# A change to a kernel

A Trainium2 kernel in Tile for eight cores. Each change is traced through the code before it is run; then its result is given, and at the end why.

## The inputs

From the reference program:

~~~python
D_MODEL = 1024
BATCH = 1
SEQ = 512
DEPTH = 2
GRID_W = 64
CTX_LEN = 256
HEAD_DIM = 64
NA_HEADS = 6
NA_WIN_R = 8
NA_WIN_C = 16
SG_GROUPS = 4
SG_CHUNK = 128
GQA_Q_HEADS = 6
GQA_KV_HEADS = 2
Q_BLOCK = 128
ROPE_THETA = 10000.0
D_A = NA_HEADS * HEAD_DIM
D_B = SG_GROUPS * HEAD_DIM
D_C = GQA_Q_HEADS * HEAD_DIM
D_MIX = D_A + D_B + D_C
D_KV_C = GQA_KV_HEADS * HEAD_DIM
IN_SIZES = (D_A, D_A, D_A, 2 * D_B, D_C, D_KV_C, D_KV_C)
D_IN = 3 * D_A + 2 * D_B + D_C + 2 * D_KV_C
D_FF = int(math.ceil(8 * D_MODEL / 3 / 256)) * 256
N_MOD = 6
ALPHA = (2 * DEPTH) ** 0.25
BETA = (8 * DEPTH) ** -0.25
LN_EPS = 1e-6
kernel_name = "hybrid_na_sgmlp_gqa_deepnorm_prefix"
_drawn_inputs = setup_float32
def setup_float32(seed: int = 0) -> dict:
    key = jax.random.key(0)
    ks = jax.random.split(key, 24)
    n = jax.random.normal
    f = jnp.float32
    return {
        "x": n(ks[0], (BATCH, SEQ, D_MODEL), f),
        "c": n(ks[1], (BATCH, D_MODEL), f),
        "ctx": n(ks[2], (BATCH, CTX_LEN, D_MODEL), f),
        "c_ctx": n(ks[3], (D_MODEL,), f),
        "w_mod": n(ks[4], (DEPTH, D_MODEL, N_MOD * D_MODEL), f) * (0.5 * D_MODEL ** -0.5),
        "b_mod": n(ks[5], (DEPTH, N_MOD * D_MODEL), f) * 0.02,
        "w_in": n(ks[6], (DEPTH, D_MODEL, D_IN), f) * D_MODEL ** -0.5,
        "rpb": n(ks[7], (DEPTH, NA_HEADS, 2 * NA_WIN_R - 1, 2 * NA_WIN_C - 1), f) * 0.02,
        "w_s": n(ks[8], (DEPTH, SG_GROUPS, SG_CHUNK, SG_CHUNK), f) * SG_CHUNK ** -0.5,
        "b_s": n(ks[9], (DEPTH, SG_GROUPS, SG_CHUNK), f) * 0.02,
        "g_sgu": 1.0 + 0.02 * n(ks[10], (DEPTH, D_B), f),
        "g_q": 1.0 + 0.02 * n(ks[11], (DEPTH, HEAD_DIM), f),
        "g_k": 1.0 + 0.02 * n(ks[12], (DEPTH, HEAD_DIM), f),
        "g_out": 1.0 + 0.02 * n(ks[13], (DEPTH, D_MIX), f),
        "w_o": n(ks[14], (DEPTH, D_MIX, D_MODEL), f) * (D_MIX ** -0.5 * BETA),
        "ln1_g": 1.0 + 0.02 * n(ks[15], (DEPTH, D_MODEL), f),
        "ln1_b": 0.02 * n(ks[16], (DEPTH, D_MODEL), f),
        "w_ffn_in": n(ks[17], (DEPTH, D_MODEL, 2 * D_FF), f) * D_MODEL ** -0.5,
        "w_ffn_out": n(ks[18], (DEPTH, D_FF, D_MODEL), f) * (D_FF ** -0.5 * BETA),
        "ln2_g": 1.0 + 0.02 * n(ks[19], (DEPTH, D_MODEL), f),
        "ln2_b": 0.02 * n(ks[20], (DEPTH, D_MODEL), f),
    }
def setup_float32(seed=0):
    import zlib
    import numpy as np
    out = dict(_drawn_inputs(seed))
    spreads = {}
    factors = {'b_mod': 3.26, 'rpb': 8.0, 'b_s': 8.0, 'g_sgu': 8.0, 'g_q': 8.0, 'g_k': 8.0, 'g_out': 8.0}
    for name, (base, spread) in spreads.items():
        noise = np.random.default_rng([zlib.crc32(name.encode()), seed]).standard_normal(out[name].shape)
        drawn = base * np.exp(spread * noise) if base else spread * noise
        out[name] = jnp.asarray(drawn.astype(out[name].dtype))
    for name, factor in factors.items():
        out[name] = (out[name] * factor).astype(out[name].dtype)
    return out
def setup_inputs():
    return {k: jnp.asarray(v).astype(jnp.bfloat16) for k, v in setup_float32(0).items()}
~~~

## The kernel

This version passes the check below. Parts that the changes do not touch are left out, as marked.

~~~python
import contextlib
import numpy as np
import concourse.bass as bass
from concourse import mybir
BF = mybir.dt.bfloat16
H = mybir.dt.float16
F32 = mybir.dt.float32
ALU = mybir.AluOpType
ACT = mybir.ActivationFunctionType
AX = mybir.AxisListType
G8 = [list(range(8))]
EPS = 1e-6
ALPHA = 4 ** 0.25
NEG = -1.0e30
NL = 2
DFF = 2816
FS = DFF // 8
FT = (128, 128, 96)
SYNC = mybir.DependencyInfo(mybir.DependencyClass.Sync, mybir.DependencyReason.DATA)
def input_shard_spec():
    allc = ("core_a", "core_b", "hbm")
    return {"x": (None, allc, None), "ctx": (None, allc, None), "w_ffn_out": (None, allc, None)}
def np_bf16(a):
    import ml_dtypes
    return np.ascontiguousarray(a.astype(ml_dtypes.bfloat16))
def const_tables():
    J = np.zeros((62, 128, 2), np.float32)
# ... lines 28 to 41 left out
    C = np.zeros((8, 96, 2, 2, 16), np.float32)
    S = np.zeros((8, 96, 2, 2, 16), np.float32)
# ... lines 44 to 47 left out
    CS = np.stack([C.reshape(8, 96, 64), S.reshape(8, 96, 64)], 2)
    return J, mask, np.ascontiguousarray(CS)
def kernel(tc, ins, outs):
# ... lines 51 to 53 left out
    V, A, P, D = nc.vector, nc.scalar, nc.gpsimd, nc.sync
# ... lines 55 to 71 left out
    ):
        def bank2(name):
            return psS.tile([128, 2, 512], F32, tag="S", name=name)
        def bank1(name, dt=F32):
            return psB.tile([128, 512 if dt == F32 else 1024], dt, tag="B", name=name)
# ... lines 77 to 92 left out
        def after(dma, trig):
            tc.add_manual_dep(dma.ins, trig.ins.name, SYNC, reason="weights stream behind the exchange")
        ident = cst.tile([128, 128], BF, name="ident")
        crow = cst.tile([16, 128], BF, name="crow")
        A.dma_start(out=crow[0:8, :], in_=ins["c"][0].rearrange("(k p) -> k p", p=128))
        A.dma_start(out=crow[8:16, :], in_=ins["c_ctx"].rearrange("(k p) -> k p", p=128))
        xtok = act.tile([96, 1024], BF, name="xtok", tag="big", bufs=5)
# ... lines 100 to 104 left out
        def load_wm(l, j):
            t = wts.tile([128, 8, 256], BF, name=f"wm{l}{j}", tag="wm", bufs=2)
            wm[l, j] = t
            return D.dma_start(
                out=t[:],
                in_=ins["w_mod"][l, :, bass.ds(pid * 256 + j * 2048, 256)].rearrange("(k p) c -> p k c", p=128))
        load_wm(0, 0)
        brow = [cst.tile([2, 128], BF, name="brow0"), cst.tile([10, 128], BF, name="brow1")]
        def load_brow(l):
            ds = []
            for j in range(3):
                lj = l * 3 + j
                dst = brow[0][:] if lj == 0 else brow[1][2 * lj - 2:2 * lj, :]
                if lj:
                    ds.append(D.dma_start(out=dst, in_=ins["b_mod"][l, bass.ds(pid * 256 + j * 2048, 256)].rearrange(
                        "(t p) -> t p", p=128)))
            return ds
        D.dma_start(out=brow[0][:], in_=ins["b_mod"][0, bass.ds(pid * 256, 256)].rearrange("(t p) -> t p", p=128))
        win = {}
        def load_win(l, pieces):
            if l not in win:
                win[l] = wts.tile([128, 8, 2304], BF, name=f"win{l}", tag="win")
            wv = ins["w_in"][l].rearrange("(k p) n -> p k n", p=128)
            return [D.dma_start(out=win[l][:, :, a:b], in_=wv[:, :, a:b]) for a, b in pieces]
# ... lines 129 to 131 left out
        Jt = cst.tile([62, 128, 2], BF, name="Jt")
        maskt = cst.tile([128, 64], BF, name="maskt")
        rr = cst.tile([24, NL, 62], BF, name="rr")
        def load_rr(l, e=D, pid=pid):
            return [e.dma_start(out=rr[pr * 8:(pr + 1) * 8, l, :].rearrange("i (h d) -> i h d", h=2),
                                in_=ins["rpb"][l, 2 * pr:2 * pr + 2, bass.ds(7 - pid, 8), :].rearrange("h i d -> i h d"))
                    for pr in range(3)]
        load_rr(0, P, nc.gpsimd.partition_id())
        CSt = cst.tile([96, 2, 64], F32, name="CSt")
        D.dma_start(out=CSt[:], in_=CS_d[bass.ds(pid, 1), :, :, :].rearrange("a p s f -> (a p) s f"))
        gqk = cst.tile([96, 2, NL, 64], BF, name="gqk")
        gsg = cst.tile([96, NL, 256], BF, name="gsg")
# ... lines 144 to 147 left out
        wsr = cst.tile([96, NL, 4, 128], BF, name="wsr")
        bsr = cst.tile([96, NL, 4], BF, name="bsr")
        vrow = cst.tile([80, 128], BF, name="vrow")
        identh = cst.tile([128, 128], H, name="identh")
        V.tensor_copy(identh[:], ident[:])
        ones = cst.tile([128, 128], BF, name="ones")
        V.memset(ones[:], 1.0 / 1024)
        pidt = cst.tile([128, 1], BF, name="pidt")
        V.tensor_copy(pidt[:], ones[:, bass.ds(pidv, 1)])
        epsc = cst.tile([128, 1], F32, name="epsc")
        V.memset(epsc[:], EPS)
        wz = cst.tile([128, 256], BF, name="wz")
        V.memset(wz[:], 0.0)
        def warm(bank, n):
            for _ in range(2 * n):
                mm(bank[:, 0:256], lhsT=ident[:], rhs=wz[:], start=True, stop=True)
        th = wk.tile([16, 2, 128], F32, tag="fa", bufs=2, name="th")
        csil = cst.tile([16, 128], H, name="csil")
        def sigmoid(dst, src, tmp, scale=1.0):
            A.activation(tmp, src, ACT.Exp, scale=-scale)
            A.activation(tmp, tmp, ACT.Ln, bias=1.0)
            A.activation(dst, tmp, ACT.Exp, scale=-1.0)
# ... lines 170 to 175 left out
        scT = cst.tile([128, 2, 8], H, name="scT")
        V.tensor_copy(scT[:].rearrange("p v k -> p (v k)"), pt[:, 0:16])
        bcol = cst.tile([128, 12], F32, name="bcol")
        def bias_cols(i):
            n = (2, 10)[i]
            pb = bank1(f"pb{i}", BF)
            tp(pb[:, 0:n], brow[i][:], ident[0:n, 0:n])
            V.tensor_copy(bcol[:, 2 * i:2 * i + n], pb[:, 0:n])
        bst = wk.tile([96, 2, 6], F32, tag="bst0", name="bst0")
        for i in range(2):
            V.bn_stats(bst[:, i, :], xtok[:, i * 512:(i + 1) * 512])
        bag = wk.tile([96, 4], F32, tag="bag0", name="bag0")
# ... lines 188 to 190 left out
        def mod_cols(blocks, rcv):
            for bi, (l, j) in enumerate(blocks):
                m = cst.tile([128, 2, 2, 8], F32, name=f"mv{l}{j}")
                src = rcv[:, :, bi * 4:(bi + 1) * 4].rearrange("p r (t v) -> p r t v", v=2)
                for half in range(2):
                    for v in range(2):
                        plus1 = 1.0 if (j, half) in ((0, 1), (2, 0)) else 0.0
                        V.tensor_scalar(m[:, half, v, :].rearrange("p (r t) -> p r t", t=2),
                                        src[:, half * 4:half * 4 + 4, :, v], plus1, None, op0=ALU.add)
                modg[l, j] = m
        def mod_blocks(name, blocks, defer=False):
# ... lines 202 to 209 left out
            snd = cst.tile([128, nb * 2, 2], F32, name=f"ms{name}")
# ... lines 211 to 214 left out
            rcv = cst.tile([128, 8, nb * 4], F32, name=f"mr{name}")
# ... lines 216 to 221 left out
        def mraw(l, which, v):
            return modg[l, which // 2][:, which % 2, v, :]
        def mcol(l, which, v, n):
            return modg[l, which // 2][:, which % 2, v, :].unsqueeze(2).to_broadcast([128, 8, n])
# ... lines 226 to 229 left out
        after(D.dma_start(out=win[0][:, 0:4, 1664:2048], in_=wv0[:, 0:4, 1664:2048]), ready_a)
        p2 = (pid % 2) * 64
        p4 = (pid % 4) * 32
        def load_small(l):
            ds = []
            ds.append(D.dma_start(out=wsr[0:64, l], in_=ins["w_s"][l, :, bass.ds(p2, 64), :].rearrange("g p q -> p g q")))
            ds.append(D.dma_start(out=wsr[64:96, l],
                                  in_=ins["w_s"][l, :, bass.ds(p4, 32), :].rearrange("g p q -> p g q")))
            with nc.allow_non_contiguous_dma(reason="small bias load"):
                ds.append(D.dma_start(out=bsr[0:64, l], in_=ins["b_s"][l, :, bass.ds(p2, 64)].rearrange("g p -> p g")))
                ds.append(D.dma_start(out=bsr[64:96, l], in_=ins["b_s"][l, :, bass.ds(p4, 32)].rearrange("g p -> p g")))
            return ds
        def load_vrow():
            return [D.dma_start(out=vrow[i * 16:(i + 1) * 16, :], in_=ins[nm].rearrange("l (k p) -> (l k) p", p=128))
                    for i, nm in enumerate(("g_out", "ln1_g", "ln1_b", "ln2_g", "ln2_b"))]
        def ln_gen(u, n, name, box, bank=None, tg="", fine=False):
            sq = wk.tile([128, 8, n], BF, tag=f"sq{n}{tg}", name=f"sq{name}")
# ... lines 247 to 254 left out
            m2 = wk.tile([128, n], F32, tag=f"m2{n}{tg}", name=f"m2{name}")
            A.activation(m2[:], sv[:, 0, :], ACT.Square)
            mb = wk.tile([128, n], H, tag=f"mb{n}{tg}", name=f"mb{name}")
            V.tensor_copy(mb[:], sv[:, 0, :])
            va = wk.tile([128, n], F32, tag=f"va{n}{tg}", name=f"va{name}")
            V.tensor_tensor(va[:], sv[:, 1, :], m2[:], op=ALU.subtract)
            V.tensor_scalar(va[:], va[:], 0.0, None, op0=ALU.max)
            rs = wk.tile([128, n], H, tag=f"rs{n}{tg}", name=f"rs{name}")
            A.activation(va[:], va[:], ACT.Ln, bias=epsc[:])
            A.activation(rs[:], va[:], ACT.Exp, scale=-0.5)
            d = wk.tile([128, 8, n], H, tag=f"lnd{n}{tg}", name=f"d{name}")
# ... lines 266 to 270 left out
        def postsum_gen(xin, ypsum, gE, n, name, box, bank=None, tg="", fine=False):
            u = wk.tile([128, 8, n], H, tag=f"u{n}{tg}", name=f"u{name}")
            for (k0, k1, yv) in ypsum:
                tmp = wk.tile([128, 8, n], H, tag=f"pn{n}{tg}", name=f"pn{name}{k0}")
                V.tensor_tensor(tmp[:, k0:k1], yv, gE[:, k0:k1], op=ALU.mult)
                V.scalar_tensor_tensor(u[:, k0:k1], xin[:, k0:k1, :], ALPHA, tmp[:, k0:k1], op0=ALU.mult, op1=ALU.add)
            yield from ln_gen(u[:], n, name, box, bank, tg, fine)
        exv = {}
        def expand(key, col):
            t = cst.tile([128, 8, 32], H, name=f"ex{key}".replace("(", "").replace(")", "").replace(", ", "_").replace("'", ""),
                         tag=f"ex{key[0]}{key[2]}")
            P.tensor_copy(t[:], col.unsqueeze(2).to_broadcast([128, 8, 32]))
            exv[key] = t
        def expand_ln(l, which):
            for j, nm in ((2 * which + 1, "g"), (2 * which + 2, "b")):
                expand((f"ln{which}{nm}", l, 0), vcol[:, j, l, :])
        def expand_mod(l, sc, sh, v):
            expand((f"m{sc}", l, v), mraw(l, sc, v))
            expand((f"m{sh}", l, v), mraw(l, sh, v))
        def affine(dst, src, sk, bk):
            V.tensor_tensor(src, src, exv[sk][:], op=ALU.mult)
            V.tensor_tensor(dst, src, exv[bk][:], op=ALU.add)
        def twonorm_gen(xdst, xin, ypsum, gE, n, ig, l, scE, shE, hdsts, name, bank=None, tg="", fine=False):
            box = []
            yield from postsum_gen(xin, ypsum, gE, n, name, box, bank, tg, fine)
            affine(xdst, box[0], (f"ln{ig // 2}g", l, 0), (f"ln{ig // 2}b", l, 0))
            if hdsts is not None:
                yield from ln_gen(xdst, n, f"h{name}", box, bank, tg, fine)
                affine(hdsts, box[1], scE, shE)
        def step(g):
            return next(g, StopIteration) is not StopIteration
        def fast(g):
            with tc.high_priority():
                return step(g)
        def lazy(g):
            while step(g):
                pass
        def drain(*gs):
            for g in gs:
                while fast(g):
                    pass
        biasb, wsx, wsc = [], [], []
        def bias_setup(l):
            pr_ = bank1(f"prr{l}", BF)
            tp(pr_[0:62, 0:24], rr[:, l, :], ident[0:24, 0:24])
            rT = cst.tile([62, 24], BF, name=f"rT{l}")
            V.tensor_copy(rT[:], pr_[0:62, 0:24])
            yield
            bb = cst.tile([128, 3, 8, 64], BF, name=f"bias{l}", tag="bias")
# ... lines 320 to 337 left out
        h = act.tile([128, 8, 96], H, tag="h", bufs=2, name="h0")
        A.activation(bag[:, 2:3], bag[:, 1:2], ACT.Ln, bias=epsc[0:96])
        A.activation(bag[:, 3:4], bag[:, 2:3], ACT.Exp, scale=-0.5)
        xh0 = act.tile([96, 1024], H, tag="big", bufs=5, name="xh0")
        V.tensor_scalar(xh0[:], xtok[:], bag[:, 0:1], bag[:, 3:4], op0=ALU.subtract, op1=ALU.mult)
        pxh = bank1("pxh", H)
        warm(bank1("pwm"), 1)
        for k in range(8):
            tp(pxh[:, k * 96:(k + 1) * 96], xh0[:, k * 128:(k + 1) * 128], identh[0:96, 0:96])
# ... lines 347 to 349 left out
        xT = act.tile([128, 8, 96], H, tag="xT", bufs=2, name="xT0")
        xhT = wk.tile([128, 8, 96], H, tag="rB", bufs=2, name="xhT0")
# ... lines 352 to 364 left out
        def rope_tables(l, e):
            rc = cst.tile([96, 8, 64], F32, name=f"rc{l}")
            rsn = cst.tile([96, 8, 64], F32, name=f"rsn{l}")
            ropeC.append(rc)
            ropeS.append(rsn)
            for i, (a, b) in ((1, (6, 8)), (0, (0, 6))):
                g8 = cst.tile([96, 2, 64], F32, name=f"g8{l}{i}", tag="g8", bufs=2)
# ... lines 372 to 381 left out
        bdx = act.tile([128, 6, 128], H, name="bdx")
        bdc = act.tile([128, 3, 2, 64], H, name="bdc")
        P.memset(bdx[:], 0.0)
        P.memset(bdc[:], 0.0)
        pc = [act.tile([128, 8, 96], H, name=f"pc{i}") for i in range(3)]
# ... lines 387 to 389 left out
        def drain_ret(g):
            while True:
                try:
                    next(g)
                except StopIteration as e:
                    return e.value
        def project_kv(*a):
            return drain_ret(kv_gen(*a))
        def kv_gen(l, p0, p1, name, gate=None, nw=0):
# ... lines 399 to 401 left out
            if l not in gk:
                gk[l] = act.tile([128, 8, 4, 96], H, name=f"gk{l}", tag="gk")
                gvt[l] = act.tile([96, 8, 776], H, name=f"gv{l}", tag="gv")
            hh = h[:, :, p0:p1]
            tpos = dict(tile_position=(0, 64)) if p0 else {}
            pkv = bank1(f"pkv{name}")
            warm(pkv, nw)
            for k in range(8):
                mm(pkv[pr_, 0:256], lhsT=hh[:, k, :], rhs=w[:, k, 2048:2304], start=(k == 0), stop=(k == 7), **tpos)
            if p0 == 0:
                sh[l] = (wk.tile([96, 8, 64], H, tag="qr", name=f"qr{name}"),
                         wk.tile([96, 776], H, tag="vs", name=f"vs{name}"))
            qr, vs = sh[l]
            def rope_gen(src, h0, h1, dsts):
                nh = h1 - h0
                sfx = "c" if p0 else "k" if h0 else ""
                qk = wk.tile([96, nh * 64], F32, tag="rB" + sfx, bufs=2, name=f"qk{name}{h0}")
                A.copy(qk[pr_, 0:nh * 64], src)
                sq = wk.tile([96, nh * 64], F32, tag="rB" + sfx, bufs=2, name=f"qsq{name}{h0}")
                A.activation(sq[pr_, 0:nh * 64], src, ACT.Square)
                ss = wk.tile([96, 8], F32, tag="qss" + sfx, name=f"qss{name}{h0}")
# ... lines 423 to 427 left out
                t1 = wk.tile([96, nh * 64], F32, tag="rA" + sfx, bufs=2, name=f"t1{name}{h0}")
                t2 = wk.tile([96, nh * 64], F32, tag="rA" + sfx, bufs=2, name=f"t2{name}{h0}")
# ... lines 430 to 445 left out
            kT = wk.tile([128, 4, 96], H, tag=f"kT{p0}", name=f"kT{name}")
# ... lines 447 to 475 left out
        def project_q(l, p0, p1, name, qr, rope):
            project_qa(l, p0, p1, name)
            drain(project_qc(l, p0, p1, name, qr, rope))
# ... lines 479 to 495 left out
        def project_qc(l, p0, p1, name, qr, rope):
            w = win[l]
            pr_ = slice(p0, p1)
            hh = h[:, :, p0:p1]
            if True:
                pqc = bank1(f"pqc{name}")
                for k in range(8):
                    mm(pqc[pr_, 0:384], lhsT=hh[:, k, :], rhs=w[:, k, 1664:2048], start=(k == 0), stop=(k == 7))
                yield from rope(pqc[pr_, 0:384], 0, 6, [(b * 3, b * 3 + 3, qr[pr_, 0:6, :].rearrange("p (a b) c -> p b a c", b=2)[:, b])
                                             for b in range(2)])
# ... lines 506 to 519 left out
        def project_z(l, p0, p1, name, vs, gate=None):
# ... lines 521 to 524 left out
            if True:
                z = wk.tile([96, 512], F32, tag="z", name=f"z{name}")
                E = P if l else V
                z2 = wk.tile([96, 512], F32, tag="z2", name=f"z2{name}")
                z2s[l] = z2
                for a, b in ((256, 512), (0, 256)):
# ... lines 531 to 544 left out
                    if a:
                        bs_ = wk.tile([96, 6], F32, tag="bst", name=f"bst{name}")
                        V.bn_stats(bs_[pr_], z2z)
                        bg = wk.tile([96, 4], F32, tag="bag", name=f"bag{name}")
# ... lines 549 to 553 left out
                        vn = wk.tile([96, 256], H, tag="vn", name=f"vn{name}")
# ... lines 555 to 561 left out
        def load_wo(l):
            wo[l] = wts.tile([128, 8, 1024], BF, name=f"wo{l}", tag="wo")
            wv = ins["w_o"][l].rearrange("(k p) n -> p k n", p=128)
            return [D.dma_start(out=wo[l][:, k:k + 4], in_=wv[:, k:k + 4]) for k in (0, 4)]
        def load_ffn(l):
            wfi[l] = wts.tile([128, 2, 8, FS], BF, name=f"wfi{l}", tag="wfi")
            fv = ins["w_ffn_in"][l].rearrange("(k p) n -> p k n", p=128)
            ds = [D.dma_start(out=wfi[l][:, s], in_=fv[:, :, bass.ds(pid * FS + s * DFF, FS)]) for s in range(2)]
            wfo[l] = wts.tile([128, 3, 1024], BF, name=f"wfo{l}", tag="wfo")
            ds.append(D.dma_start(out=wfo[l][:, 0:2, :],
                                  in_=ins["w_ffn_out"][l, 0:256, :].rearrange("(k p) n -> p k n", p=128)))
            ds.append(D.dma_start(out=wfo[l][0:96, 2, :], in_=ins["w_ffn_out"][l, 256:352, :]))
            return ds
        wo0 = []
        def gate0(trig):
            ds = [D.dma_start(out=win[0][:, 4:8, 1664:2048], in_=wv0[:, 4:8, 1664:2048])] + load_win(0, [(1408, 1664)])
            ds.append(D.dma_start(out=gsg[:], in_=ins["g_sgu"][:, :].unsqueeze(0).broadcast_to([96, NL, 256])))
            ds += load_win(0, [(1152, 1408)])
            ds += load_brow(0) + load_brow(1) + [load_wm(0, 1), load_wm(0, 2)] + load_vrow() + load_small(0)
            wo0[:] = load_wo(0)
            ds += wo0[0:1]
            for d_ in ds:
                after(d_, trig[0])
        def gate_s(trig):
            global_tr.append(trig)
        global_tr = []
        vcol = cst.tile([128, 5, NL, 8], F32, name="vcol")
        def cols():
            pvv_ = bank1("pvv_", BF)
            tp(pvv_[:, 0:80], vrow[:], ident[0:80, 0:80])
            V.tensor_copy(vcol[:].rearrange("p a l k -> p (a l k)"), pvv_[:, 0:80])
        def spat_setup(l):
            wx = cst.tile([64, 2, 4, 64], BF, name=f"wsx{l}", tag="wsx")
# ... lines 595 to 602 left out
            if l == 0:
                wc = cst.tile([96, 4, 4, 32], BF, name=f"wsc{l}")
# ... lines 605 to 619 left out
        def pv_(ob, PT, q0, qs, hd, u, l, tpos):
            vc0 = hd * 65 if u < 3 else 390 + (hd - 6) // 3 * 65
            for r in range(8):
                mm(ob, lhsT=PT[:, r, q0:q0 + qs[0]:qs[1]] if qs[1] > 1 else PT[:, r, q0:q0 + qs[0]],
                   rhs=gvt[l][:, r, vc0:vc0 + 65], start=(r == 0), stop=(r == 7), **tpos)
        def heads_of(u):
            return [(hf, 2 * u + hf if u < 3 else 6 + hf * 3 + (u - 3)) for hf in range(2)]
        def finish_gen(on, O, rows, c0, name):
            n = rows.stop - rows.start
            rden = wk.tile([96, 6], F32, tag="rden", bufs=2, name=f"rden{name}")
            Ov = O[rows, 0:390].rearrange("p (h c) -> p h c", c=65)
            V.reciprocal(rden[rows], Ov[:, :, 64])
            V.tensor_tensor(on[rows, c0:c0 + 384].rearrange("p (h c) -> p h c", c=64), Ov[:, :, 0:64],
                            rden[rows].unsqueeze(2).to_broadcast([n, 6, 64]), op=ALU.mult)
            yield
            yield from group_norm_gen(on, rows, c0, 384, name)
        def group_norm(*a):
            for _ in group_norm_gen(*a):
                pass
        def finish_heads(*a):
            for _ in finish_gen(*a):
                pass
        def group_norm_gen(on, rows, c0, width, name):
            junk = wk.tile([96, 384], BF, tag="junk", name=f"junk{name}")
            ssq = wk.tile([96, 2], F32, tag="ssq", bufs=2, name=f"ssq{name}")
            A.activation(junk[rows, 0:width], on[rows, c0:c0 + width], ACT.Square, accum_out=ssq[rows, 0:1])
            A.activation(ssq[rows, 1:2], ssq[rows, 0:1], ACT.Ln, scale=1.0 / width, bias=epsc[rows])
            A.activation(ssq[rows, 1:2], ssq[rows, 1:2], ACT.Exp, scale=-0.5)
            yield
            V.tensor_scalar(on[rows, c0:c0 + width], on[rows, c0:c0 + width], ssq[rows, 1:2], None, op0=ALU.mult)
        def attention_x(l, on, plan, nwarm=4):
# ... lines 651 to 653 left out
            def scores(u):
                ks = u if u < 3 else 3
                S = bank2(f"S{l}{u}")
                if u == 0:
                    warm(S[:, 0], nwarm)
                for b in range(2):
                    sp = S[:, b, 0:384]
                    mm(sp, lhsT=bdx[:, u, :], rhs=gk[l][:, b * 4:b * 4 + 4, ks, :], start=True, stop=(u >= 3))
                    if u < 3:
                        mm(sp.rearrange("p (i c) -> p i c", c=96)[:, :, 0:64], lhsT=ident[:],
                           rhs=biasb[l][:, u, b * 4:b * 4 + 4, :], start=False, stop=True)
                Ss[u] = S
            def rowmax(u):
                mx = wk.tile([128, 1], F32, tag="mx", bufs=4, name=f"mx{l}{u}")
                V.tensor_reduce(mx[:], Ss[u][:, :, 0:384], axis=AX.XY, op=ALU.max, negate=True)
                mxs[u] = mx
            def expo(u):
                Pms[u] = wk.tile([128, 8, 96], H, tag="Pm", bufs=2, name=f"Pm{l}{u}")
                S, mx = Ss[u], mxs[u]
                A.activation(Pms[u][:].rearrange("p (b r) c -> p b (r c)", b=2), S[:, :, 0:384], ACT.Exp, bias=mx[:])
            def flip(u):
                pT = bank1(f"pT{l}{u}", H)
                for r in range(8):
                    tp(pT[0:96, r * 128:(r + 1) * 128], Pms[u][:, r, :], identh[:])
                pTs[u] = pT
            def unload(u, on_dve):
                PTs[u] = wk.tile([96, 8, 128], H, tag="PT", bufs=2, name=f"PT{l}{u}")
                (V.tensor_copy if on_dve else A.copy)(PTs[u][:].rearrange("p r q -> p (r q)"), pTs[u][0:96, :])
            def values(u):
                if u % 3 == 0:
                    Os[u // 3] = bank1(f"O{l}{u}")
                O = Os[u // 3]
                for hf, hd in heads_of(u):
                    pv_(O[0:64, (hd % 6) * 65:(hd % 6) * 65 + 65], PTs[u], hf, (128 - hf, 2), hd, u, l, {})
                if u % 3 == 2:
                    fin[u] = finish_gen(on, O, rows, 0 if u < 3 else 640, f"x{l}{u}")
            for op in plan:
# ... lines 691 to 694 left out
                elif op[0] == "W":
                    nwb[0] += 1
                    warm(bank1(f"wb{l}{nwb[0]}"), int(op[1]))
                elif op[0] == "N":
                    step(fin[int(op[1])])
                else:
                    dict(S=scores, M=rowmax, E=expo, F=flip, V=values)[op[0]](int(op[1]))
        def attention_c(l, on):
# ... lines 703 to 705 left out
            def scores(gi):
                S = bank2(f"Sc{l}{gi}")[:, 0]
                for ui in range(2):
                    u = gi * 2 + ui
                    mm(S[ui * 64:ui * 64 + 64, 0:256], lhsT=bdc[:, u % 3, u // 3, :],
                       rhs=gk[l][:, :, u if u < 3 else 3, 64:96], start=True, stop=True, tile_position=(0, ui * 64))
                mx = wk.tile([128, 1], F32, tag="mx", bufs=4, name=f"mxc{l}{gi}")
                V.tensor_reduce(mx[:], S[:, 0:256], axis=AX.X, op=ALU.max, negate=True)
                A.activation(pc[gi][:, :, 64:96], S[:, 0:256].rearrange("p (r c) -> p r c", c=32), ACT.Exp, bias=mx[:])
            def flip(gi):
                pT = psS.tile([128, 2, 1024], H, tag="S", name=f"pTc{l}{gi}")[:, 0]
                for r in range(8):
                    tp(pT[0:96, r * 128:(r + 1) * 128], pc[gi][:, r, :], identh[:])
                PTs[gi] = wk.tile([96, 8, 128], H, tag="rB", bufs=2, name=f"PTc{l}{gi}")
                V.tensor_copy(PTs[gi][:].rearrange("p r q -> p (r q)"), pT[0:96, :])
            def values(gi):
                for ui in range(2):
                    u = gi * 2 + ui
                    for hf, hd in heads_of(u):
                        pv_(O2[rows, hd // 6, (hd % 6) * 65:(hd % 6) * 65 + 65], PTs[gi], ui * 64 + hf * 32, (32, 1),
                            hd, u, l, dict(tile_position=(0, 64)))
# ... lines 727 to 744 left out
        def spat_in(l, rows):
            if rows.start == 0:
                vx = wk.tile([64, 2, 256], H, tag="vx", name=f"vx{l}")
                V.tensor_copy(vx[:], gvt[l][0:64, bass.ds((pidv // 2) * 2, 2), 520:776])
            else:
                vx = wk.tile([96, 4, 256], H, tag="vx", name=f"vcx{l}")
                V.tensor_copy(vx[64:96], gvt[l][64:96, bass.ds((pidv // 4) * 4, 4), 520:776])
            vin[l, rows.start] = vx
        def spatial(*a):
            lazy(spatial_gen(*a))
        def spatial_gen(l, on, rows):
# ... lines 756 to 761 left out
                for g in range(4):
                    for hf in range(2):
                        mm(pmx[0:64, g * 64:g * 64 + 64], lhsT=wsx[l][:, hf, g, :], rhs=vx[:, hf, g * 64:g * 64 + 64],
                           start=(hf == 0), stop=(hf == 1))
            else:
                vcx = vin[l, 64]
                for g in range(4):
                    for qd in range(4):
                        mm(pmx[64:96, g * 64:g * 64 + 64], lhsT=wsc[l][64:96, qd, g, :],
                           rhs=vcx[64:96, qd, g * 64:g * 64 + 64],
                           start=(qd == 0), stop=(qd == 3), tile_position=(64, 64))
            ms = wk.tile([96, 256], F32, tag="z", name=f"mixs{l}{rows.start}")
            V.tensor_tensor(ms[rows].rearrange("p (g c) -> p g c", c=64),
                            pmx[rows, 0:256].rearrange("p (g c) -> p g c", c=64),
                            bsr[rows, l, :].unsqueeze(2).to_broadcast([n, 4, 64]), op=ALU.add)
            V.tensor_tensor(on[rows, 384:640], ms[rows], z2s[l][rows, 0:256], op=ALU.mult)
            yield from group_norm_gen(on, rows, 384, 256, f"s{l}{rows.start}")
        def merge_gen(l, on, rows, xin, dst, box, name, nw=0, fine=False):
            n = rows.stop - rows.start
            v = rows.start // 64
            poT = bank1(f"poT{name}", H) if v == 0 else psS.tile([128, 2, 1024], H, tag="S", name=f"poT{name}")[:, 0]
            oT = wk.tile([128, 8, 64], H, tag="oT", name=f"oT{name}")
            if v == 0:
                py = [bank1(f"py{name}{b}") for b in range(2)]
            else:
                pyt = bank2(f"py{name}")
                py = [pyt[:, b] for b in range(2)]
            wb = bank2(f"warm{name}")[:, 0] if nw else None
            for ka, kb in ((0, 5), (5, 8)) if v else ((0, 3), (3, 5), (5, 8)):
                for k in range(ka, kb):
                    if k == 3 and v == 0:
                        warm(bank1(f"wo{name}"), 1)
                    tp(poT[:, k * n:(k + 1) * n], on[rows, k * 128:(k + 1) * 128], identh[rows, rows])
                V.tensor_tensor(oT[:, ka:kb, 0:n], poT[:, ka * n:kb * n].rearrange("p (k t) -> p k t", t=n),
                                vcol[:, 0, l, ka:kb].unsqueeze(2).to_broadcast([128, kb - ka, n]), op=ALU.mult)
                yield
                for d in range(8):
                    for k in range(ka, kb):
                        mm(py[d // 4][:, (d % 4) * n:(d % 4) * n + n], lhsT=wo[l][:, k, d * 128:(d + 1) * 128],
                           rhs=oT[:, k, 0:n], start=(k == 0 and d % 4 == 0), stop=(k == 7 and d % 4 == 3))
            warm(wb, nw // 2)
            h2 = act.tile([128, 2, 8, 32], H, tag="h2", bufs=2, name=f"h2{name}")
            np_ = n // 32
            def half(i):
                ts = slice(i * 32, i * 32 + 32)
                yv = [(b * 4, b * 4 + 4, py[b][:, 0:4 * n].rearrange("p (k t) -> p k t", k=4)[:, :, ts]) for b in range(2)]
                yield from twonorm_gen(dst[:, :, ts], xin[:, :, ts], yv, mcol(l, 2, v, 32), 32, 1, l, ("m4", l, v),
                                       ("m3", l, v), h2[:, i], f"{name}{i}", bank2 if v else None,
                                       "b" if i else "", fine)
                t = act.tile([128, 8, 8, 32], H, tag="big", bufs=5, name=f"hall{name}{i}")
                box.append((t, gather([(t[:].rearrange("p r k t -> p r (k t)"), h2[:, i].rearrange("p k t -> p (k t)"),
                                        "R p f -> S p R f")], stream=f"h{i}")))
            subs = [half(i) for i in range(np_)]
            ns = 0
            while subs:
                for g in list(subs):
                    if step(g):
                        ns += 1
                        warm(wb, nw + 1 if nw and ns == 4 else nw // 2)
                        yield
                    else:
                        subs.remove(g)
                        if subs:
                            warm(wb, nw // 2)
            if v == 0:
                wm = wb if nw else bank1(f"wm{name}")
                warm(wm, 9 if nw else 5)
                if not nw:
                    yield
                    warm(wm, 1)
        yrs, tr_y = {}, {}
        def ffn_in(l, hall, f, gT, name):
            m = FT[f]
            ab = bank1(f"ab{name}{f}")
            for s in range(2):
                for k in range(8):
                    mm(ab[0:m, s * 256:(s + 1) * 256], lhsT=wfi[l][:, s, k, f * 128:f * 128 + m],
                       rhs=hall[:, :, k, :], start=(k == 0), stop=(k == 7))
            ac = wk.tile([128, 256], F32, tag="fa", bufs=2, name=f"fa{name}{f}")
            V.tensor_scalar(ac[0:m], ab[0:m, 0:256], -40.0, None, op0=ALU.max)
            sg = wk.tile([128, 256], F32, tag="fs", bufs=2, name=f"fs{name}{f}")
            sigmoid(sg[0:m], ac[0:m], sg[0:m])
            V.tensor_tensor(ac[0:m], ac[0:m], ab[0:m, 256:512], op=ALU.mult)
            V.tensor_tensor(gT[0:m, f, :], ac[0:m], sg[0:m], op=ALU.mult)
        def ffn_out(l, gT, name):
            ys = act.tile([128, 8, 8, 32], H, tag="big", bufs=5, name=f"ys{name}")
            for d2 in range(4):
                py = bank1(f"pf{name}{d2}")
                for dd in range(2):
                    d = d2 * 2 + dd
                    for f in range(3):
                        m = FT[f]
                        mm(py[:, dd * 256:(dd + 1) * 256], lhsT=wfo[l][0:m, f, d * 128:(d + 1) * 128],
                           rhs=gT[0:m, f, :], start=(f == 0), stop=(f == 2))
                src = py[:].rearrange("p (d s t) -> p s d t", d=2, s=8)
                (A.copy if d2 % 2 else V.tensor_copy)(ys[:, :, d2 * 2:d2 * 2 + 2, :], src)
                if d2 == 1:
                    yield
            yr = act.tile([128, 8, 256], H, tag="big", bufs=5, name=f"yr{name}")
            tr_y[name] = gather([(yr[:], ys[:].rearrange("p s d t -> p s (d t)"), None)], stream="y")
            yrs[name] = yr
        gTs = {}
        def ffn_plan(l, srcs, plan, outs_):
            for op in plan:
                if not isinstance(op, str):
                    op() if callable(op) else step(op)
                elif op[0] == "o":
                    if op[1] not in outs_:
                        outs_[op[1]] = ffn_out(l, gTs[l, op[1]], f"{op[1]}{l}")
                    step(outs_[op[1]])
                else:
                    if op[1] == "0":
                        gTs[l, op[0]] = wk.tile([128, 3, 256], BF, tag="gT", bufs=2, name=f"gT{op[0]}{l}")
                    if True:
                        ffn_in(l, srcs[op[0]](), int(op[1]), gTs[l, op[0]], f"{op[0]}{l}")
        def post_gen(l, i, dst, x1, name, hdst=None, fine=False):
            sl = slice(i * 32, i * 32 + 32)
            ps = bank1(f"ysum{name}")
            for r in range(8):
                mm(ps[:, 0:256], lhsT=identh[:], rhs=yrs[name][:, r, :], start=(r == 0), stop=(r == 7))
            yv = [(0, 8, ps[:, 0:256].rearrange("p (k t) -> p k t", k=8))]
            yield from twonorm_gen(dst[:, :, sl], x1[:, :, sl], yv, mcol(l, 5, i // 2, 32), 32, 3, l,
                                   ("m1", l + 1, i // 2), ("m0", l + 1, i // 2),
                                   hdst[:, :, sl] if hdst is not None else None, f"q{name}", fine=fine)
        XR, CR = slice(0, 64), slice(64, 96)
        ons = act.tile([96, 1024], H, name="ons", tag="ons")
        mods_b_cols = None
        def mods_b():
            bias_cols(1)
            nonlocal mods_b_cols
            tr, mods_b_cols, _ = mod_blocks("b", [(0, 1), (0, 2)], True)
            ds = wo0[1:] + load_ffn(0) + load_small(1) + load_rr(1) + [load_wm(1, 0), load_wm(1, 1)]
            for d_ in ds:
                after(d_, global_tr[0][0])
        def late_setup():
            cols()
            spat_setup(0)
        Q, Z = lambda: step(q0), lambda: step(z0)
        sp = spatial_gen(0, ons, XR)
        x1 = act.tile([128, 8, 96], H, tag="x1", name="x10")
        hx, hc = [], []
        def chain_x():
            yield from merge_gen(0, ons, XR, xT[:, :, XR], x1[:, :, XR], hx, "x0")
        def chain_c():
            yield from attention_c(0, ons)
            yield
            spatial(0, ons, CR)
            yield
            yield from merge_gen(0, ons, CR, xT[:, :, CR], x1[:, :, CR], hc, "c0")
        X, C = chain_x(), chain_c()
        attention_x(0, ons, [
            "S0", "M0", "S1", "E0", "M1", "W2", "E1", "F0", "C0d", "S2", "M2", Q, "F1", "E2", "W1", Q, "C1a", "V0", Z, Z,
            "F2", lambda: drain(q0), "C2a", "V1", lambda: flip_q(0, 0, 96, "j0", pj0[0]), "W2", "S3", "M3", "V2", Z, "E3", "S4",
            "M4", "E4", Z, "W1", late_setup, "N2", "F3", Z, "C3d", Z, "S5", "W1", Z, "M5", "V3", mods_b, "F4", Z, "E5", "C4d", Z,
            "W1", "F5", "V4", "N2", lambda: spat_in(0, XR), "C5d", "N2", Z, lambda: step(sp), "W1", "V5", "N5", lambda: step(sp), "N5",
            "N5"])
        stack2.close()
        nx = 0
        while nx < 8:
            fast(X)
            nx += 1
            if nx == 2:
                mods_b_cols()
                expand_ln(0, 0)
                expand_mod(0, 4, 3, 0)
                expand_mod(0, 4, 3, 1)
                expand_ln(0, 1)
            if nx < 4 or nx in (5, 7):
                step(C)
            if nx == 7:
                step(C)
        step(C)
        lazy(X)
        for d_ in load_win(1, [(384, 768), (2048, 2304), (768, 1152), (0, 384), (1664, 2048), (1152, 1664)]):
            after(d_, hx[1][1][0])
        xN = act.tile([128, 8, 96], H, tag="xT", bufs=2, name="xT1")
        h1 = act.tile([128, 8, 96], H, tag="h", bufs=2, name="h1")
        def mods_c():
            mod_blocks("c", [(1, 0), (1, 1)])
            expand_mod(1, 1, 0, 0)
            expand_mod(1, 1, 0, 1)
            after(load_wm(1, 2), hx[1][1][0])
        def late_wo():
            wo1 = load_wo(1)
            after(wo1[0], hc[0][1][0])
            after(wo1[1], hc[0][1][0])
        FC = lambda: fast(C)
        outs_, late_d = {}, []
        bs1 = bias_setup(1)
        Pa, Pb = post_gen(0, 0, xN, x1, "a0", h1), post_gen(0, 1, xN, x1, "b0", h1, True)
        ffn_plan(0, dict(a=lambda: hx[0][0], b=lambda: hx[1][0], c=lambda: hc[0][0]), [
            "a0", C, "a1", "a2", FC, lambda: drain(rope_tables(1, P)), "b0", FC, FC, "b1", FC, "b2", mods_c, "oa", FC,
            "oa", lambda: drain(C), "ob", "ob", late_wo, Pa, "c0", "c1", Pa, "c2", Pb,
            lambda: late_d.append(mod_blocks("d", [(1, 2)], defer=True)[1]), lambda: drain(Pa)], outs_)
        h = h1
        Pc = post_gen(0, 2, xN, x1, "c0", h1, True)
        kv_done = []
        kvx = kv_gen(1, 0, 64, "x1", None)
        stack3 = contextlib.ExitStack()
        stack3.enter_context(tc.manual_schedule(engines={mybir.EngineType.DVE, mybir.EngineType.Activation}))
        ffn_plan(0, {}, ["oc", Pb, "oc"], outs_)
        for d_ in load_ffn(1):
            after(d_, tr_y["c0"][0])
        h = h1
        step(bs1)
        warm(bank1("wq1"), 2)
        step(Pb)
        step(bs1)
        warm(bank1("wq0"), 3)
        step(Pb)
        warm(bank1("wq3"), 3)
        step(Pb)
        lazy(Pb)
        step(Pc)
        step(bs1)
        step(kvx)
        step(Pc)
        step(bs1)
        step(Pc)
        step(kvx)
        step(bs1)
        step(Pc)
        step(kvx)
        project_qa(1, 0, 64, "x1")
        pjx = pjs["x1"]
        q1 = project_qc(1, 0, 64, "x1", pjx[0], pjx[1])
        z1 = project_z(1, 0, 64, "x1", pjx[2], lambda tr: after(tr[0], kv_done[0][1]))
        lazy(Pc)
        step(kvx)
        step(bs1)
        kvc = kv_gen(1, 64, 96, "c1", kv_done.append, 1)
        step(kvc)
        drain(kvx)
        step(kvc)
        step(kvc)
        step(kvc)
        drain(kvc)
        drain(bs1)
        step(q1)
        step(z1)
        stack3.close()
        late_d[0]()
        expand_ln(1, 0)
        expand_mod(1, 4, 3, 0)
        expand_ln(1, 1)
        on2 = act.tile([96, 1024], H, name="on2", tag="ons")
        Q, Z = lambda: step(q1), lambda: step(z1)
        sp = spatial_gen(1, on2, XR)
        x2 = act.tile([128, 8, 96], H, tag="x1", name="x11")
        hx = []
        X2 = merge_gen(1, on2, XR, xN[:, :, XR], x2[:, :, XR], hx, "x1o", 4)
        X = lambda: step(X2)
        with tc.manual_schedule(engines={mybir.EngineType.DVE, mybir.EngineType.Activation}):
            attention_x(1, on2, [
                "S0", "M0", "S1", "E0", "M1", "E1", Q, lambda: spat_setup(1), "W2", Z, Z, "F0", "C0d", lambda: drain(q1), "S2",
                lambda: flip_q(1, 0, 64, "x1", pjx[0]), "F1", "M2", "C1d", "V0", "E2", Z, "S3", "W2", "M3", Z, Z, "F2", "V1", "C2d",
                "E3", "S4", "W1", "M4", "V2", "N2", Z, "F3", "E4", "C3d", "S5", Z, "M5", "V3", "F4", "E5", "C4d", Z, "N2", "F5", "V4",
                lambda: spat_in(1, XR), "C5d", "N2", Z, lambda: step(sp), "W1", "V5", "W1", X, "N5", lambda: step(sp), "N5", X, "N5", X], 0)
        drain(X2)
        allw = wts.tile([128, 8, 2304], BF, name="allw", tag="win")
        xF = act.tile([128, 8, 64], H, tag="xT", bufs=2, name="xF")
        def final(i, nm):
            sl = slice(i * 32, i * 32 + 32)
            yield from post_gen(1, i, xF, x2, nm, None, True)
            yield
            pf = bank1(f"pfin{i}", H)
            for k in range(8):
                tp(pf[0:32, k * 128:(k + 1) * 128], xF[:, k, sl], identh[:])
            fin = act.tile([32, 1024], BF, name=f"fin{i}", tag="big", bufs=5)
            V.tensor_copy(fin[:], pf[0:32, :])
            allx = allw[0:32, :, i * 1024:(i + 1) * 1024]
            gather([(allx, fin[:], "R p f -> S p R f")], stream="o")
            D.dma_start(out=out[0].rearrange("(r i p) d -> i p r d", p=32, i=2)[i], in_=allx)
        Pa = final(0, "a1")
        ffn_plan(1, dict(a=lambda: hx[0][0], b=lambda: hx[1][0]), [
            "a0", "a1", "a2", "b0", "b1", "oa", "b2", "oa", "ob", "ob"], {})
        Pb = final(1, "b1")
        with tc.manual_schedule(engines={mybir.EngineType.DVE, mybir.EngineType.Activation}):
            step(Pa)
            step(Pa)
            warm(bank1("wf1"), 2)
            step(Pb)
            step(Pa)
            step(Pb)
            lazy(Pa)
            warm(bank1("wf2"), 4)
            lazy(Pb)
~~~

## The check

Each version is built for the chip and then run in the instruction-level simulator with its race detector on. The run must end, and the outputs must be finite and agree with the reference within bounds. A version can fail by a data race, a semaphore race, a deadlock, NaN or inf, wrong values, a read of memory that it has not written, or a refusal by the build. The simulator fills memory that was never written with NaN and refuses most reads of bytes that still belong to an earlier tile. Tile gives a tile its slot at its first write; tiles of one tag take their slots in the order in which the code first writes them, while other ready work may be reordered; a deadlock over slots is found when the kernel is built. The race detector takes semaphore waits and drains, with what follows from them, as order. Queue order serves between TensorE's matmuls and transposes, except in the row-tile case below; on another engine it does not order a compute instruction's write after an earlier compute instruction's read, whatever the distance. It also counts as data races, when nothing orders them, two engines on one PSUM bank and 32-partition quadrant, reads included; two matmuls from different row tiles of one tiling mode into one bank and quadrant; and two Pool instructions in which different Q7 cores both read or both write the same 16 partitions, the cores being counted from each operand's start partition. A wait on an engine's compute instruction covers its earlier compute instructions. Most reads of SBUF or PSUM bytes last written under another tensor's name are refused, padding included.

## Change 1, to the kernel above

~~~diff
--- before.py
+++ after.py
@@ -959,25 +959,24 @@
         kvx = kv_gen(1, 0, 64, "x1", None)
         stack3 = contextlib.ExitStack()
         stack3.enter_context(tc.manual_schedule(engines={mybir.EngineType.DVE, mybir.EngineType.Activation}))
-        ffn_plan(0, {}, ["oc", Pb, "oc"], outs_)
+        ffn_plan(0, {}, ["oc", "oc"], outs_)
         for d_ in load_ffn(1):
             after(d_, tr_y["c0"][0])
         h = h1
+        step(Pb)
         step(bs1)
         warm(bank1("wq1"), 2)
+        step(bs1)
+        step(Pb)
+        warm(bank1("wq0"), 3)
+        step(Pc)
         step(Pb)
         step(bs1)
-        warm(bank1("wq0"), 3)
-        step(Pb)
-        warm(bank1("wq3"), 3)
-        step(Pb)
+        step(Pc)
         lazy(Pb)
-        step(Pc)
-        step(bs1)
-        step(kvx)
-        step(Pc)
         step(bs1)
         step(Pc)
+        step(kvx)
         step(kvx)
         step(bs1)
         step(Pc)
@@ -999,8 +998,8 @@
         drain(bs1)
         step(q1)
         step(z1)
+        late_d[0]()
         stack3.close()
-        late_d[0]()
         expand_ln(1, 0)
         expand_mod(1, 4, 3, 0)
         expand_ln(1, 1)
~~~

### Trace

1. Hunk by hunk.
   - `ffn_plan(0, {}, ["oc", "oc"], outs_)` drops a `Pb` step between the two `oc` steps. A `step(Pb)` now follows `h = h1`.
   - The second `step(bs1)` moves directly behind `warm(bank1("wq1"), 2)`.
   - `wq3` and its warm are dropped, which removes one tag "B" tile.
   - `step(Pc)` now starts before `lazy(Pb)`. The wk tags involved are u32, pn32, sq32, m232, mb32, va32, rs32 and lnd32.
   - The first `step(kvx)` moves behind the third `step(Pc)`.
   - `late_d[0]()` moves inside the manual schedule of DVE and Activation.

2. Data readiness. `Pc` reads `yrs["c0"]`, which is set in the second `oc` step; both versions step `Pc` after it. `kvx` reads `h[:, :, 0:64]`, whose columns 32:64 come from `Pb`. `lazy(Pb)` still precedes the first `kvx` step, and `lazy(Pc)` still precedes the `kvc` steps. This closes.

3. `bs1`. It is stepped five times before `project_qa` in both versions, then once more and drained. `rr` for layer 1 was loaded in `mods_b`. Lines 320 to 337 are left out; the printed part writes `pr_` and copies it to `rT` before the first yield, with nothing from `Pb` involved. No fault is visible.

4. `late_d[0]()` is the deferred column work of block "d". `mod_cols` writes fresh `cst` tiles from `rcv` with `V.tensor_scalar`. The exchange was started by `mod_blocks("d", ..., defer=True)` before this region, so at the end of the region DVE waits on work already issued. `expand_mod(1, 4, 3, 0)` and its readers still follow. The body of `mod_blocks` is partly unseen, but the printed order closes this.

5. Step positions of the new interleave. `Pb` had step 1 in the earlier `ffn_plan`. The new order is Pb2, bs, bs, Pb3, Pc1, Pb4, bs, Pc2, lazy(Pb), bs, Pc3, kvx. Formerly Pb2 to Pb5 and `lazy(Pb)` all came before Pc1. `Pb` and `Pc` both have n = 32, `fine=True` and the default `tg=""`, so every wk tile in `ln_gen` has the same tag in both.

6. Do these tags have one slot? The wk pool line is left out. Tags needing more say `bufs=2` or `bufs=4`, and `half(i)` in `merge_gen` passes `"b" if i else ""` to give interleaved halves separate tags. Both point to one slot by default.

7. Where does a fine `ln_gen` yield? Lines 247-254 and 266-270 are unseen; from m2 to the allocation of `d` no yield is printed. Without `fine` there is one yield per norm: three merge yields, four from the halves and one at the end make the eight that `nx < 8` drives. In the passing `final` part, also manual, the order is Pa1, Pa2, Pb1, Pa3, Pb2. Pb1 writes tag u32 in `postsum_gen`. With one slot, Pa's `u` must have been read for the last time by the end of Pa2, so the second yield lies behind the first write of `d`. There, Pa3 finishes its `affine` before Pb2 writes the next rs32 and lnd32.

8. Two yields per norm also fit the old counts: `Pb` has four yields and the fifth step ends it; `Pc` takes four steps and then `lazy(Pc)`.

9. Pc1 beside Pb3. Pb3 finishes the first norm, runs `affine(xdst, box[0], ...)` and writes the second norm's sq. Pc1 writes u32 and pn32, whose Pb tiles are dead, because the second `ln_gen` reads `xdst`. The sq32 tile waits on PE matmuls only, and these do not wait for Pc's sq. This place closes.

10. Pc2 beside Pb4. Pb4 writes the second norm's `rs` and `d`, then yields. Their remaining reads, ending with `affine(hdsts, box[1], scE, shE)` on DVE, are traced in `lazy(Pb)`, after Pc2. Pc2 writes rs32 with `A.activation(rs[:], va[:], ACT.Exp, scale=-0.5)` and lnd32 for Pc. Those first writes need slots that Pb releases only at its affine.

11. Can the scheduler pull Pb's affine ahead? `tc.manual_schedule` names DVE and Activation, so code order stands on both. Pc's `d` on DVE would wait for Pb's affine queued behind it on DVE: a slot cycle. Wherever the second yield falls after the write of `d`, `box[1]` is still live.

12. Weighing. Data order, `kvx`, `bs1` and `late_d` closed. The rs32 and lnd32 slots, taken by `Pc` while `Pb` still holds them under fixed DVE order, are the fault met first, when the kernel is built. The unseen pool depth and yield lines keep some doubt. A deadlock is forecast.

Verdict before the run: it deadlocks (chance of passing: 27 in 100).

### Result

The version deadlocked.

~~~text
concourse.bass_interp.DeadlockException: Deadlock detected!
Tile exln1g_1_0_2610 (needed by I-2611, InstTensorCopy from kernel.py::282) is waiting for a slot of tag 'exln1g0' of pool 'cst' (bufs=1); all of that tag's slots are held by exln1g_0_0_1029.
Tile exln1b_1_0_2612 (needed by I-2613, InstTensorCopy from kernel.py::282) is waiting for a slot of tag 'exln1b0' of pool 'cst' (bufs=1); all of that tag's slots are held by exln1b_0_0_1031.
Tile dqc0_2344 (needed by I-2345, InstTensorTensor from kernel.py::266) is waiting for a slot of tag 'lnd32' of pool 'wk' (bufs=1); all of that tag's slots are held by dhqb0_2282.
Tile rsqc0_2341 (needed by I-2343, InstActivation from kernel.py::264) is waiting for a slot of tag 'rs32' of pool 'wk' (bufs=1); all of that tag's slots are held by rshqb0_2279.
If the tiles on a line above must be live at the same time, raise bufs= for their tag or give some of them another tag.
Core 0, ins I-2346, InstTensorTensor from kernel.py::269 deadlocked waiting for instruction I-2345, InstTensorTensor from kernel.py::266 to start in instruction I-2346
Core 0, ins I-2347, InstTensorTensor from kernel.py::291 deadlocked waiting for instruction I-2346, InstTensorTensor from kernel.py::269 to complete in instruction I-2347
Core 0, ins I-2348, InstTensorTensor from kernel.py::292 deadlocked waiting for instruction I-2347, InstTensorTensor from kernel.py::291 to complete in instruction I-2348
Core 0, ins I-2349, InstTensorTensor from kernel.py::333 deadlocked waiting for instruction I-2348, InstTensorTensor from kernel.py::292 to start in instruction I-2349
Core 0, ins I-2350, InstTensorTensor from kernel.py::269 deadlocked waiting for instruction I-2343, InstActivation from kernel.py::264 to complete in instruction I-2350
Core 0, ins I-2350, InstTensorTensor from kernel.py::269 deadlocked waiting for instruction I-2345, InstTensorTensor from kernel.py::266 to complete in instruction I-2350
[cut]
~~~

## Trying a fix

Steps 10 and 11 found it: `dqc0` lacks the `lnd32` slot that `dhqb0` holds, and `rsqc0` lacks `rs32` of `rshqb0`; I-2346 to I-2348 queue behind I-2345. The second `step(Pc)` must follow `lazy(Pb)`. The cut message's `exln1g0` and `exln1b0` lines likely only follow.

~~~diff
--- before.py
+++ after.py
@@ -973,6 +973,6 @@
         step(Pb)
         step(bs1)
+        lazy(Pb)
         step(Pc)
-        lazy(Pb)
         step(bs1)
         step(Pc)
~~~

With `lazy(Pb)` first, Pb's last multiply and affine stand ahead of Pc's `rs` and `d` on DVE, so the single slots come free. The early first `step(Pc)` stays; the stuck instructions lie beyond it, which suggests that it closes. The risks left are PSUM slots of tag "B" around the doubled `step(kvx)` and the unseen body of `late_d[0]()` under fixed DVE order. Neither looks likely. Chance of passing: 84 in 100.

The patched version passed the check.

The pass confirms that the cycle is gone; the patched version was not run on a chip. The cycle closes over `lnd32`: I-2345, the first write of `dqc0` on DVE, stands ahead of Pb's multiply I-2346 and affine I-2347 and I-2348. The try's phrase "Pc's `rs` and `d` on DVE" is wrong about `rs`: I-2343 writes it on Activation. That write waits for the last read of `rshqb0`, the multiply I-2346, so the `rs32` line only follows from the stuck I-2345. The patch cures the fault by order and gives up only the overlap of the second `step(Pc)` with the end of `Pb`. "must follow `lazy(Pb)`" is too strong: with `tg="b"` handed through `post_gen` for `Pc`, other tags would serve, untried. No run tested the remaining hunks alone.

## Why change 1 failed

The rule is one slot per tag under a fixed engine order: a new tile's first write may not stand ahead of the last read of the tile that holds the slot on the same engine, and across engines that read may not wait, directly or through others, for the new write. It comes from the message, which gives the slot counts, and from the code, where `tc.manual_schedule` names DVE. The original kernel was protected because it ran `lazy(Pb)` before any `step(Pc)`.

On a chip. The build stops while the instructions are being ordered, so no program exists and nothing reaches a chip.

The trace in hindsight. The forecast was right. Step 11 decided it, and it holds, as do the positions that step 10 gives. Step 10 is wrong that Pb releases both slots only at its affine: `rs32` comes free at the multiply before it, as I-2346 and I-2350 at line 269 show. Step 12 names `rs32` beside `lnd32` as the fault, but only `lnd32` closes the cycle. Recounted: `Pb` has five steps in the original before `lazy(Pb)` and four in the failing version, where `Pc` has two before `lazy(Pb)`; the patched version leaves `Pc` one. Steps 6 and 7 rested on the left-out pool line and unseen yields of `ln_gen`; the message settles bufs=1 for both tags and bears out a second yield behind the first write of `d`. Step 4, on `late_d[0]()` inside the region, rested partly on the unseen `mod_blocks`; the patched version keeps that move and passes, though the move alone was not run. The first `step(Pc)` beside `Pb`, the place that step 9 closes, also stays in the version that passes.

To carry over. When two generators that share single-slot tags are interleaved under a manual schedule, check at each yield which tiles are still unread, and that the other generator's next step does not first-write the same tag ahead of the last read on the same fixed-order engine. Where the two are on different engines, check that the last read does not itself wait for something behind the new write.
